# A change to a kernel

A Trainium2 kernel in raw Bass. Each change is traced through the code before it is run; then its result is given, and at the end why.

## The inputs

From the reference program:

~~~python
D_MODEL = 1024
BATCH = 1
SEQ = 512
DEPTH = 1
D_MIX = D_MODEL
M_HEADS = 4
M_HEAD_DIM = 128
D_MLSTM = M_HEADS * M_HEAD_DIM
D_GMLP = D_MIX - D_MLSTM
G_GROUPS = 4
G_DIM = D_GMLP // G_GROUPS
CHUNK = 128
CONV_K = 4
N_EXPERTS = 32
TOP_K = 4
D_FF = D_MODEL
SWIGLU_LIMIT = 7.0
SWIGLU_ALPHA = 1.702
MOE_BLOCK = 128
EPS = 1e-6
PROJ_SIZES = (D_MLSTM, D_MLSTM, D_MLSTM, D_MLSTM, M_HEADS, M_HEADS, D_GMLP, D_GMLP)
D_PROJ = sum(PROJ_SIZES)
kernel_name = "hybrid_mlstm_gmlp_moe"
_drawn_inputs = setup_inputs
def setup_inputs(seed: int = 0) -> dict:
    key = jax.random.key(seed)
    ks = jax.random.split(key, 24)
    nrm = lambda k, shape, s: jax.random.normal(k, shape, jnp.float32) * s
    L = DEPTH
    return {
        "x": nrm(ks[0], (BATCH, SEQ, D_MODEL), 1.0),
        "norm1_gain": 1.0 + nrm(ks[1], (L, D_MODEL), 0.05),
        "w_in": nrm(ks[2], (L, D_MODEL, D_PROJ), D_MODEL ** -0.5),
        "conv_qk": nrm(ks[3], (L, CONV_K, 2 * D_MLSTM), CONV_K ** -0.5),
        "b_igate": nrm(ks[4], (L, M_HEADS), 0.1),
        "b_fgate": jnp.linspace(3.0, 6.0, M_HEADS, dtype=jnp.float32)[None] + nrm(ks[5], (L, M_HEADS), 0.1),
        "mlstm_norm_gain": 1.0 + nrm(ks[6], (L, M_HEADS, M_HEAD_DIM), 0.05),
        "gmlp_ln_gain": 1.0 + nrm(ks[7], (L, D_GMLP), 0.05),
        "w_spatial": nrm(ks[8], (L, G_GROUPS, CHUNK, CHUNK), CHUNK ** -0.5),
        "b_spatial": 1.0 + nrm(ks[9], (L, G_GROUPS, CHUNK), 0.1),
        "gmlp_out_gain": 1.0 + nrm(ks[10], (L, D_GMLP), 0.05),
        "w_out": nrm(ks[11], (L, D_MIX, D_MODEL), D_MIX ** -0.5),
        "norm2_gain": 1.0 + nrm(ks[12], (L, D_MODEL), 0.05),
        "w_router": nrm(ks[13], (L, D_MODEL, N_EXPERTS), D_MODEL ** -0.5),
        "b_router": nrm(ks[14], (L, N_EXPERTS), 0.01),
        "w_up": nrm(ks[15], (L, N_EXPERTS, D_MODEL, 2 * D_FF), D_MODEL ** -0.5),
        "b_up": nrm(ks[16], (L, N_EXPERTS, 2 * D_FF), 0.02),
        "w_down": nrm(ks[17], (L, N_EXPERTS, D_FF, D_MODEL), D_FF ** -0.5),
        "b_down": nrm(ks[18], (L, N_EXPERTS, D_MODEL), 0.02),
        "final_gain": 1.0 + nrm(ks[19], (D_MODEL,), 0.05),
    }
def setup_inputs(seed=0):
    import zlib
    import numpy as np
    out = dict(_drawn_inputs(seed))
    spreads = {}
    factors = {'b_igate': 64.0, 'b_up': 6.246, 'b_down': 7.218}
    for name, (base, spread) in spreads.items():
        noise = np.random.default_rng([zlib.crc32(name.encode()), seed]).standard_normal(out[name].shape)
        drawn = base * np.exp(spread * noise) if base else spread * noise
        out[name] = __import__('jax').numpy.asarray(drawn.astype(out[name].dtype))
    for name, factor in factors.items():
        out[name] = (out[name] * factor).astype(out[name].dtype)
    return out
~~~

## The kernel

This version passes the check below. Parts that the changes do not touch are left out, as marked.

~~~python
import concourse.bass as bass
from concourse import mybir
from contextlib import ExitStack
f32 = mybir.dt.float32
f16 = mybir.dt.float16
i32 = mybir.dt.int32
u32 = mybir.dt.uint32
ALU = mybir.AluOpType
ACT = mybir.ActivationFunctionType
AXX = mybir.AxisListType.X
P = 128
T = 512
D = 1024
NT = T // P
NK = D // P
H = 4
HD = 128
DH = H * HD
NE = 32
TOPK = 4
BT = 32
NBMAX = T * TOPK // BT + NE
NROW = (T + BT) * H
YROW = (T * TOPK + BT) * H
QC = D // H
# ... lines 26 to 29 left out
def hybrid_layer(nc, x, norm1_gain, w_in, conv_qk, b_igate, b_fgate, mlstm_norm_gain, gmlp_ln_gain,
# ... lines 31 to 33 left out
    with ctx:
        def sb(name, shape, dt=f32):
            return ctx.enter_context(nc.sbuf_tensor(name, shape, dt))
        def sem(name):
            return ctx.enter_context(nc.semaphore(name))
# ... lines 39 to 44 left out
        W = [sb("W0", [P, WSZ]), sb("W1", [P, WSZ])]
# ... lines 46 to 51 left out
        ident = sb("ident", [P, P])
        n2g = sb("n2g", [P, NK])
        idx_tab = sb("idx_tab", [P, NBMAX], u32)
        gate_tab = sb("gate_tab", [P, NBMAX + 1])
        order_tab = sb("order_tab", [P, NE], i32)
        base_tab = sb("base_tab", [P, NE + 3], i32)
        idx_g = sb("idx_g", [P, 1], u32)
# ... lines 59 to 65 left out
        xg, xT, ysb = m(QC), m(QC), m(QC)
# ... lines 67 to 86 left out
        st = m(64)
        R = W[1]
# ... lines 89 to 100 left out
        G = R[:, 18456:24576]
# ... lines 102 to 108 left out
        n2row = [G[:, 2040:2552], G[:, 4620:5132]]
# ... lines 110 to 123 left out
        S = W[0][:, 2 * UPH:3 * UPH]
        xres = S[:, 0:4096].rearrange("p (c n) -> p c n", c=NT)
# ... lines 126 to 134 left out
        def r(n):
            off[0] += n
            return R[:, off[0] - n:off[0]]
# ... lines 138 to 140 left out
        gate = r(16).rearrange("p (c k) -> p c k", c=NT)
        gsum = r(4)
        grec = r(4)
        OH = r(512).rearrange("p (c k e) -> p c k e", c=NT, k=TOPK)
        OHD = r(512).rearrange("p (c k e) -> p c k e", c=NT, k=TOPK)
        Mk = r(128).rearrange("p (c e) -> p c e", c=NT)
        pos = r(128).rearrange("p (c e) -> p c e", c=NT)
        iota_i = r(96).bitcast(i32)
        iota_f = r(96)
        tokm_i = r(16).bitcast(i32)
        tokm = r(16)
        part_i = r(4).bitcast(i32)
        partf = r(4)
        ones = r(128)
        stri = r(128)
        tre = r(36)
        cnt = r(8)
        cnt_i = cnt.bitcast(i32)
        nbb = r(128 + NE)
# ... lines 160 to 169 stand in the diff
        lo16, hi16 = r(8).bitcast(f16), r(8).bitcast(f16)
        U16 = r(256).bitcast(f16).rearrange("p (a t) -> p a t", a=16)
        UT16 = r(256).bitcast(f16).rearrange("p (a t) -> p a t", a=16)
        G16 = r(768).bitcast(f16).rearrange("p (a g) -> p a g", a=16)
        Ug = r(512).rearrange("p (a t) -> p a t", a=16)
        tok_s, gate_s = r(48).bitcast(f16)[0:BT, :], r(96)[0:BT, :]
# ... lines 176 to 193 stand in the diff
        s_grp = sems("s_grp", 6)
        s_wo, s_xres = sem("s_wo"), sem("s_xres")
        s_const, s_gpart, s_gparte = sem("s_const"), sem("s_gpart"), sem("s_gparte")
        s_xsq, s_xs, s_xT, s_xTe = sem("s_xsq"), sem("s_xs"), sem("s_xT"), sem("s_xTe")
# ... lines 198 to 210 left out
        s_hT, s_hTe, s_out, s_h, s_h2, s_hs = (sem("s_hT"), sem("s_hTe"), sem("s_out"), sem("s_h"), sem("s_h2"),
                                              sem("s_hs"))
        s_nT, s_nTe, s_lg, s_lge = sem("s_nT"), sem("s_nTe"), sem("s_lg"), sem("s_lge")
# ... lines 214 to 226 stand in the diff
        m_u = sems("m_u", 4)
        m_z, m_gl, m_sg, m_lc, m_t, m_act, m_aT = (sem(n) for n in ("m_z", "m_gl", "m_sg", "m_lc", "m_t", "m_act",
                                                                   "m_aT"))
        m_yh = sem("m_yh")
        m_y, m_yb, m_ys, m_sc, m_is, m_ig = sem("m_y"), sem("m_yb"), sem("m_ys"), sem("m_sc"), sem("m_is"), sem("m_ig")
# ... lines 232 to 237 left out
            def link(ins):
                n[0] += 1
                ins.then_inc(ch[name], 1)
                eng.wait_ge(ch[name], n[0])
# ... lines 242 to 252 left out
        def load_bias_up(eng, par, e):
            src = b_up[0, e].rearrange("e (a j c) -> (e j) a c", j=H, c=128)
            eng.dma_start(bias_up[par][0:P:BT, :].rearrange("p (a c) -> p a c", c=128), src).then_inc(s_bu[par], 16)
        def load_bias_dn(eng, par, e):
            src = b_down[0, e].rearrange("e (j c) -> (e j) c", j=H)
            eng.dma_start(bias_dn[par][0:P:BT, :], src).then_inc(s_bd[par], 16)
        block = ctx.enter_context(nc.Block())
        @block.sync
        def _(sp):
# ... lines 262 to 277 left out
            sp.dma_start(yrow[0:T * TOPK * H, :].rearrange("(p r) (a n) -> p (r a) n", p=P, n=128),
                         yzero.unsqueeze(1).broadcast_to([P, T * TOPK * H * 2 // P, 128])).then_inc(s_yclear, 16)
            sp.wait_ge(s_proj, 24)
            for c in range(NT):
                sp.dma_start(xres[:, c, :], x[0, P * c:P * (c + 1), :]).then_inc(s_xres, 16)
            def first(par, n):
                load_piece(sp, par, n, slice(par, par + 1))
            first(0, 0)
            first(0, 1)
# ... lines 287 to 289 left out
            for n in range(2):
                sp.dma_start(n2row[n], norm2_gain[:, 512 * n:512 * (n + 1)].broadcast_to([P, 512])).then_inc(s_n2row, 16)
            first(1, 1)
            first(1, 4)
            sp.wait_ge(s_hTe, 2 * NT)
# ... lines 295 to 311 stand in the diff
            first(1, 3)
            with sp.Fori(1, NE // 2) as i:
                for par in range(2):
                    e = bass.ts(sp.value_load(order_tab[0:1, bass.ts(2 * i + par, 1)], min_val=0, max_val=NE - 1), 1)
                    done = sp.value_load(base_tab[0:1, bass.ts(2 * i + (par - 1), 1)], min_val=1, max_val=NBMAX - 1)
                    for n in range(6):
                        sp.wait_ge((*m_u, m_yh, m_y)[n], done)
# ... lines 319 to 330 left out
            done = sp.value_load(base_tab[0:1, NE - 1:NE], min_val=NE - 1, max_val=NBMAX - 2)
            plain = sp.value_load(base_tab[0:1, NE - 2:NE - 1], min_val=NE - 2, max_val=NBMAX - 3)
            sp.wait_ge(m_u[3], done)
# ... lines 334 to 336 left out
            for c in range(NT):
                rows = slice(P * H * TOPK * c, P * H * TOPK * (c + 1))
                sp.dma_start(yfin[:, c, :], yrow[rows, :].rearrange("(p r) n -> p (r n)", r=H * TOPK))\
# ... lines 340 to 342 left out
            sp.dma_start(grow, final_gain.rearrange("(a n) -> a n", a=1).broadcast_to([P, D])).then_inc(s_late, 16)
            sp.wait_ge(f_ready, 1)
            for c in range(NT):
                rows = slice(P * H * c, P * H * (c + 1))
# ... lines 347 to 352 left out
        def _(pool):
# ... lines 354 to 376 left out
            pool.affine_select(out=wspT.rearrange("p (g t) -> p g t", g=H), in_=wspT.rearrange("p (g t) -> p g t", g=H),
                               compare_op=ALU.is_ge, fill=0.0, base=0,
                               pattern=[[0, H], [1, P]], channel_multiplier=-1).then_inc(s_wspm, 1)
            def heads(c):
                pool.wait_ge(s_lsq, H * (c + 1))
                rstd(st[:, 24:28], HD, s_lr)
            def gate_in(c):
                pool.wait_ge(s_vsq, c + 1)
                rstd(st[:, 16 + c:17 + c], DH, s_vr)
            def gate_out(c):
                pool.wait_ge(s_hsq, c + 1)
                rstd(st[:, 20 + c:21 + c], DH, s_hsr)
# ... lines 389 to 394 left out
            pool.memset(misc[:, BIAS0:BIAS0 + 2 * (512 + QC)], 0.0).then_inc(s_bz, 1)
            pool.iota(iota_i, pattern=[[1, NBMAX]], base=0, channel_multiplier=0).then_inc(s_rc, 1)
            pool.iota(tokm_i, pattern=[[TOPK * P, NT], [1, TOPK]], base=-TOPK * T, channel_multiplier=TOPK)\
                .then_inc(s_rc, 1)
            pool.iota(part_i[:, 0:1], pattern=[[0, 1]], base=0, channel_multiplier=1).then_inc(s_rc, 1)
            pool.memset(ones, 1.0).then_inc(s_rc, 1)
            pool.memset(ones16, 1.0).then_inc(s_rc, 1)
            pool.memset(zrow, 0.0).then_inc(s_rc, 1)
            link(pool.memset(stri, 1.0))
            link(pool.affine_select(out=stri, in_=stri, compare_op=ALU.is_gt, fill=0.0, base=0,
                                    pattern=[[1, P]], channel_multiplier=-1))
            pool.tensor_copy(stri16, stri).then_inc(s_rc, 1)
            link(pool.memset(tre, 1.0))
            pool.affine_select(out=tre, in_=tre, compare_op=ALU.is_gt, fill=0.0, base=0,
                               pattern=[[1, 36]], channel_multiplier=-1).then_inc(s_rc, 1)
            pool.wait_ge(s_rc, 8)
            pool.dma_start(hsrow[T * H:NROW, :], zrow).then_inc(s_trash, 16)
            for c in range(NT):
                pool.wait_ge(s_h2, c + 1)
                rstd(st[:, 40 + c:41 + c], D, s_hr)
# ... lines 415 to 424 stand in the diff
                    .then_inc(m_xg, 16)
            def scatter(g):
                pool.tensor_copy(idx_s[:], idx_y[:, bass.ts(g, 1)]).then_inc(m_is, 1)
# ... lines 428 to 430 left out
                pool.indirect_dma_start(out=yrow, out_offset=bass.IndirectOffsetOnAxis(ap=idx_s[:, 0:1], axis=0),
                                        in_=ysb, in_offset=None).then_inc(m_sc, 16)
            def scatter_add(g):
                pool.tensor_copy(idx_s[:], idx_tab[:, bass.ts(g, 1)]).then_inc(m_is, 1)
                pool.wait_ge(m_is, g + 1)
                pool.wait_ge(m_ys, g + 1)
# ... lines 437 to 448 stand in the diff
            gather(3)
            pool.wait_ge(s_ytab, 1)
            pool.wait_ge(s_yclear, 16)
            scatter(0)
            with pool.Fori(4, add_from + 3) as g:
                pool.wait_ge(m_xT, g)
                pool.nop(nofuse=True)
                gather(g)
# ... lines 457 to 459 left out
            with pool.If_lt(pool.to_reg(add_from + 2), pool.to_reg(total)):
                with pool.Fori(add_from + 3, total + 1) as g:
                    pool.wait_ge(m_xT, g)
                    pool.nop(nofuse=True)
                    gather(g)
# ... lines 465 to 467 left out
            for back in (2, 1):
                g = pool.value_load(base_tab[0:1, NE + back:NE + back + 1], min_val=NE - back, max_val=NBMAX - 1 - back)
                pool.wait_ge(m_sc, 16 * g)
                pool.nop(nofuse=True)
# ... lines 472 to 478 stand in the diff
                pool.wait_ge(f_sq, c + 1)
                rstd(st_f[:, c:c + 1], D, f_r)
        @block.scalar
        def _(act):
# ... lines 483 to 489 left out
            for c in range(NT):
                act.wait_ge(s_tile[c], 16)
                act.activation(qkT[:, 2 * c:2 * c + 2, :], xin[:, c, :].rearrange("p (a n) -> p a n", a=2), ACT.Square,
                               accum_out=st[:, c:c + 1]).then_inc(s_xsq, 1)
            act.dma_start(bg[:, 0:4], b_igate.broadcast_to([P, H])).then_inc(s_gb, 16)
            act.dma_start(bg[:, 4:8], b_fgate.broadcast_to([P, H])).then_inc(s_gb, 16)
            act.dma_start(lng, gmlp_ln_gain.broadcast_to([P, DH])).then_inc(s_small, 16)
            act.dma_start(rb, b_router.broadcast_to([P, NE])).then_inc(s_small, 16)
# ... lines 498 to 534 left out
            def squares_vg(c):
                act.wait_ge(s_vnm, c + 1)
                after_squares()
                act.activation(vsqj, vg[:, c, :], ACT.Square, bias=st[:, 12 + c:13 + c],
                               accum_out=st[:, 16 + c:17 + c]).then_inc(s_vsq, 1)
                squares[0] = (s_vsq, c + 1)
            def squares_gating(c):
                act.wait_ge(s_hg, c + 1)
                after_squares()
                act.activation(vsqj, hcat[:, c, DH:D], ACT.Square, accum_out=st[:, 20 + c:21 + c]).then_inc(s_hsq, 1)
# ... lines 545 to 553 left out
            def squares_heads(c):
                act.wait_ge(s_xc, c + 1)
                after_squares()
                for h in range(H):
                    act.activation(vsqj[:, HD * h:HD * (h + 1)], hcat[:, c, HD * h:HD * (h + 1)], ACT.Square,
                                   accum_out=st[:, 24 + h:25 + h]).then_inc(s_lsq, 1)
                squares[0] = (s_lsq, H * (c + 1))
            def squares_h(c):
# ... lines 562 to 564 left out
                act.activation(sq1k, xres[:, c, :], ACT.Square, accum_out=st[:, 40 + c:41 + c]).then_inc(s_h2, 1)
                act.wait_ge(s_hr, c + 1)
                act.wait_ge(s_hpre, 2 * c + 2)
                act.activation(HS[:, c % 2, :], HS[:, c % 2, :], ACT.Copy, scale=st[:, 40 + c:41 + c]).then_inc(s_hs, 1)
                act.wait_ge(s_hs, c + 1)
                rows = slice(P * H * c, P * H * (c + 1))
                act.dma_start(hsrow[rows, :].rearrange("(p j) n -> p (j n)", j=H), HS[:, c % 2, :])\
                    .then_inc(s_rowst[c % 2], 16)
                act.dma_start(hres[rows, :].rearrange("(p j) n -> p (j n)", j=H), xres[:, c, :]).then_inc(s_hst, 16)
# ... lines 574 to 588 left out
            act.activation(gate, gate, ACT.Exp).then_inc(s_ex, 1)
            act.wait_ge(s_ug, 1)
            act.activation(G32, G16, ACT.Copy).then_inc(s_g32, 1)
            act.wait_ge(s_tab, 1)
            total = act.value_load(base_tab[0:1, NE:NE + 1], min_val=NE, max_val=NBMAX - 1)
# ... lines 594 to 602 left out
        def _(dve):
# ... lines 604 to 607 left out
            def x_norm(c):
                dve.wait_ge(s_xr, c + 1)
                V.tensor_scalar(xin[:, c, :], xin[:, c, :], st[:, c:c + 1], None, ALU.mult).then_inc(s_xs, 1)
# ... lines 611 to 634 left out
            V.scalar_tensor_tensor(lf.rearrange("p (c h) -> p c h", c=NT), gf[:, :, 4:8], 0.0, gtmp,
                                   ALU.min, ALU.subtract).then_inc(s_lf, 1)
# ... lines 637 to 652 left out
            def gates_rows():
# ... lines 654 to 677 left out
                V.tensor_tensor(Qq[3], negM, bT, ALU.subtract).then_inc(s_q, 1)
# ... lines 679 to 694 left out
            def vg_mean(c):
                dve.wait_ge(s_pev, 17 + 2 * c)
                V.tensor_scalar(st[:, 12 + c:13 + c], st[:, 8 + c:9 + c], -1.0 / DH, None, ALU.mult).then_inc(s_vnm, 1)
# ... lines 698 to 725 left out
            def numerators(c):
                if c >= 1:
                    dve.wait_ge(s_hm, c)
                for h in range(H):
# ... lines 730 to 734 left out
                    else:
# ... lines 736 to 739 left out
                        V.tensor_tensor(ND[:, h, :], ND[:, h, :], b[:, 0:129], ALU.add).then_inc(s_nd, 1)
                dve.wait_ge(s_nd, H * (c + 1))
            def heads_norm(c):
# ... lines 743 to 750 left out
                V.tensor_tensor(hc, hc, neg.unsqueeze(2).broadcast_to([P, H, HD]), ALU.add).then_inc(s_xc, 1)
# ... lines 752 to 765 left out
            def residual(c, n):
# ... lines 767 to 770 left out
                V.tensor_tensor(xres[:, c, s], B[n][:], xres[:, c, s], ALU.add).then_inc(s_h, 1)
# ... lines 772 to 775 left out
            def second_gain(c, n):
                if n == 0:
                    if c >= 2:
                        dve.wait_ge(s_rowst[c % 2], 16)
# ... lines 780 to 785 left out
                ins.then_inc(s_hpre, 1)
# ... lines 787 to 792 left out
            def top_experts(c):
# ... lines 794 to 801 left out
                link(V.tensor_tensor(OH[:, c], iota_f[:, 0:NE].unsqueeze(1).broadcast_to([P, TOPK, NE]),
                                     idxf[:, c, :].unsqueeze(2).broadcast_to([P, TOPK, NE]), ALU.is_equal))
                link(V.tensor_reduce(Mk[:, c, :], OH[:, c].rearrange("p k e -> p e k"), AXX, ALU.add))
                V.tensor_copy(Mk16[:, c, :], Mk[:, c, :]).then_inc(s_mk, 1)
# ... lines 806 to 818 left out
            for c in range(NT):
# ... lines 820 to 830 left out
                if c == 0:
                    dve.wait_ge(s_rc, 8)
                    V.tensor_copy(iota_f, iota_i)
                    V.tensor_copy(iota16, iota_i)
                    V.tensor_copy(tokm, tokm_i)
                    V.tensor_copy(spread16, ident[0:BT, 0:BT].unsqueeze(1).broadcast_to([BT, H, BT]))
                    V.tensor_copy(spread, ident[0:BT, 0:BT].unsqueeze(1).broadcast_to([BT, H, BT]))
                    V.tensor_scalar(part_i[:, 1:2], part_i[:, 0:1], 5, None, ALU.logical_shift_right)
                    link(V.tensor_scalar(part_i[:, 2:3], part_i[:, 0:1], 31, None, ALU.bitwise_and))
                    link(V.tensor_copy(partf[:, 1:3], part_i[:, 1:3]))
# ... lines 841 to 899 stand in the diff
            V.tensor_copy(base_tab[:, 0:NE + 1], B[7][:, 0:NE + 1])
            V.tensor_scalar(base_tab[:, NE + 1:NE + 2], B[7][:, NE:NE + 1], -1.0, None, ALU.add)
            V.tensor_scalar(base_tab[:, NE + 2:NE + 3], B[7][:, NE:NE + 1], -2.0, None, ALU.add)
            link(V.tensor_copy(order_tab[:], B[7][:, 64:64 + NE]))
            dve.wait_ge(s_spread, 1)
            V.tensor_scalar(rowf, B[4][:, 0:NBMAX], 0.0, partf[:, 2:3], ALU.is_equal, ALU.mult)
            link(V.tensor_scalar(tok_i, B[4][:, 0:NBMAX], float(T * TOPK), None, ALU.add))
            link(V.tensor_scalar(tok_i, tok_i, 2, 2, ALU.logical_shift_right, ALU.logical_shift_left))
# ... lines 908 to 919 stand in the diff
                dve.wait_ge(s_spread, 2)
                V.tensor_copy(gate_tab[:, 1:NBMAX + 1], B[6][:, 0:NBMAX]).then_inc(s_gtab, 1)
                dve.wait_ge(s_gtab, 1)
            def block_front(g, par, lead):
                glu, lin = z[:, 0:256], z[:, 256:512]
                if lead:
                    dve.wait_ge(m_aT, g)
                dve.wait_ge(m_u[3], g + 1)
                V.tensor_tensor(z, B[0][:], bias_up[par], ALU.add).then_inc(m_z, 1)
# ... lines 929 to 932 left out
                V.scalar_tensor_tensor(lin, lin, 1.0, glu, ALU.add, ALU.mult).then_inc(m_t, 1)
                dve.wait_ge(m_t, g + 1)
                dve.wait_ge(m_sg, g + 1)
# ... lines 936 to 942 stand in the diff
                V.tensor_tensor(ysb, B[5][:, 0:QC], bias_dn[par], ALU.add).then_inc(m_yb, 1)
                dve.wait_ge(m_yb, g + 1)
                V.tensor_scalar(ysb, ysb, gate_tab[:, bass.ts(g, 1)], None, ALU.mult).then_inc(m_ys, 1)
            def act_turn(g, lead):
                if lead:
                    dve.wait_ge(m_y, g)
# ... lines 949 to 955 stand in the diff
            def expert(par, i, first, last):
                dve.wait_ge(s_bu[par], 16 * i + 16)
                dve.nop(nofuse=True)
                V.stream_shuffle(bias_up[par], bias_up[par], [0] * BT).then_inc(s_buc, 1)
                dve.wait_ge(s_buc, 2 * i + (par + 1))
                dve.nop(nofuse=True)
                lead = not isinstance(first, int)
                block_front(first, par, lead)
                act_turn(first, lead)
                if lead:
                    block_out(first, 1 - par)
                else:
                    gates_done()
                dve.wait_ge(s_bd[par], 16 * i + 16)
                dve.nop(nofuse=True)
                V.stream_shuffle(bias_dn[par], bias_dn[par], [0] * BT).then_inc(s_bdc, 1)
                dve.wait_ge(s_bdc, 2 * i + (par + 1))
                dve.nop(nofuse=True)
                with dve.If_lt(dve.to_reg(first + 1), dve.to_reg(last)):
                    with dve.Fori(first + 1, last) as g:
                        block_front(g, par, True)
                        act_turn(g, True)
                        block_out(g, par)
            def base(e):
                return dve.value_load(base_tab[0:1, bass.ts(e, 1)], min_val=1, max_val=NBMAX - 1)
            expert(0, 0, 0, base(1))
            expert(1, 0, base(1), base(2))
            with dve.Fori(1, NE // 2) as i:
                for par in range(2):
                    expert(par, i, base(2 * i + par), base(2 * i + par + 1))
            block_out(dve.value_load(base_tab[0:1, NE:NE + 1], min_val=NE, max_val=NBMAX - 1), 1)
            def sums(c):
                dve.wait_ge(f_rows[c], 32)
                link(V.tensor_tensor(yfin[:, c, 0:2 * D], yfin[:, c, 0:2 * D], yfin[:, c, 2 * D:4 * D], ALU.add))
                link(V.tensor_tensor(yfin[:, c, 0:D], yfin[:, c, 0:D], yfin[:, c, D:2 * D], ALU.add))
            def add_residual(c):
                dve.wait_ge(s_tile[c], 32)
                V.tensor_tensor(hfin[:, c, :], hfin[:, c, :], yfin[:, c, 0:D], ALU.add).then_inc(f_sum, 1)
# ... lines 994 to 1006 left out
        def _(pe):
            mm = nc.tensor.matmul
# ... lines 1009 to 1019 left out
            nc.tensor.transpose(B[5][:, 0:60], rows_src, ident[0:60, 0:60]).then_inc(s_rT, 1)
# ... lines 1021 to 1041 left out
            for f in range(8):
# ... lines 1043 to 1049 left out
                if f == 1:
                    pe.wait_ge(s_lf, 1)
                    pe.wait_ge(s_const, 6)
                    mm(B[5][:, 0:16], tri, lf, start=True, stop=True).then_inc(s_btok, 1)
# ... lines 1054 to 1059 left out
                if f == 6:
                    pe.wait_ge(s_q, 1)
                    picks = ident[:].rearrange("p (q n) -> p q n", q=4)[:, :, 0:H]
# ... lines 1063 to 1131 left out
            def router(c):
                if c >= 1:
                    pe.wait_ge(s_nTe, 2 * c)
                for hf in range(2):
                    pe.wait_ge(s_h, 2 * c + hf + 1)
                    for k in range(4):
                        ins = nc.tensor.transpose(B[4 + hf][:, P * k:P * (k + 1)],
                                                  xres[:, c, P * (4 * hf + k):P * (4 * hf + k + 1)], ident[:])
# ... lines 1140 to 1142 left out
                for k in range(NK):
                    if k % 4 == 0:
                        pe.wait_ge(s_nTe, 2 * c + k // 4 + 1)
                    ins = mm(B[6][:, 0:NE], hnT[:, c % 2, k, :], wr[:, k, :], start=(k == 0), stop=(k == NK - 1))
# ... lines 1147 to 1152 left out
            for c in range(NT):
# ... lines 1154 to 1161 left out
                elif c == 2:
# ... lines 1163 to 1166 left out
            pe.wait_ge(s_wo, 16)
            for c in range(NT):
                project_out(c)
            router(NT - 1)
# ... lines 1171 to 1192 stand in the diff
                ins.then_inc(s_tabs, 1)
            def spread_table(n, sp, small, bank):
# ... lines 1195 to 1211 stand in the diff
                    pe.wait_ge(m_z, g)
                for k in range(NK):
                    if loaded is not None and k % 2 == 0:
                        pe.wait_ge(s_w[par][k // 2], loaded)
                        pe.nop(nofuse=True)
                    for j in range(H):
                        ins = mm(B[0][BT * j:BT * (j + 1), :].rearrange("p (g h c) -> p g h c", g=2, h=2),
                                 xT[:, BT * k:BT * (k + 1)], up(par)[:, k, :, :, P * j:P * (j + 1)],
# ... lines 1220 to 1225 stand in the diff
                for q in range(NK):
                    if loaded is not None and q % 4 == 0:
                        pe.wait_ge(s_w[par][4 + q // 4], loaded)
                        pe.nop(nofuse=True)
                    for j in range(H):
                        ins = mm(B[5][BT * j:BT * (j + 1), 0:QC], aT[:, BT * q:BT * (q + 1)],
                                 down(par)[:, q, QC * j:QC * (j + 1)], start=(q == 0), stop=(q == NK - 1))
                    if q % 4 == 3:
                        ins.then_inc(m_yh if q == 3 else m_y, 1)
            def expert(par, i, first, last):
                lead = not isinstance(first, int)
                block_up(first, par, lead, 16 * i + 16)
# ... lines 1238 to 1252 stand in the diff
                    expert(par, i, base(2 * i + par), base(2 * i + par + 1))
            total = pe.value_load(base_tab[0:1, NE:NE + 1], min_val=NE, max_val=NBMAX - 1)
            block_down(total, 1, 16 * (NE // 2))
# ... lines 1256 to 1258 left out
_OUTS = [((1, T, D), "float32")]
# ... lines 1260 to 1276 left out
~~~

## The check

Each version is built for the chip and then run in the instruction-level simulator with its race detector on. The run must end, and the outputs must be finite and agree with the reference within bounds. A version can fail by a data race, a semaphore race, a deadlock, NaN or inf, wrong values, a read of memory that it has not written, or a refusal by the build. The simulator fills memory that was never written with NaN and refuses most reads of bytes that still belong to an earlier tile. The race detector takes semaphore waits and drains, with what follows from them, as order. Queue order serves between TensorE's matmuls and transposes, except in the row-tile case below; on another engine it does not order a compute instruction's write after an earlier compute instruction's read, whatever the distance. It also counts as data races, when nothing orders them, two engines on one PSUM bank and 32-partition quadrant, reads included; two matmuls from different row tiles of one tiling mode into one bank and quadrant; and two Pool instructions in which different Q7 cores both read or both write the same 16 partitions, the cores being counted from each operand's start partition. A wait on an engine's compute instruction covers its earlier compute instructions. Most reads of SBUF or PSUM bytes last written under another tensor's name are refused, padding included.

## Change 1, to the kernel above

~~~diff
--- before.py
+++ after.py
@@ -160,10 +160,10 @@
         bbs = r(36)
         expb = r(128)
         late = r(4)
-        before = r(36)
+        before, heavier, turnb, turn = r(36), r(32), r(32), r(4)
         behind, atp = r(36), r(36)
         dest = r(16)
-        lo, hi = r(16), r(16)
+        lo, hi, hi_r = r(16), r(16), r(16)
         Mk16 = r(64).bitcast(f16).rearrange("p (c e) -> p c e", c=NT)
         ones16, stri16 = r(64).bitcast(f16), r(64).bitcast(f16)
         iota16 = r(48).bitcast(f16)
@@ -176,18 +176,16 @@
         spread16 = r(64).bitcast(f16)[0:BT, :].rearrange("p (j t) -> p j t", j=H)
         spread = r(128)[0:BT, :].rearrange("p (j t) -> p j t", j=H)
         G32 = R[:, 14360:15896].rearrange("p (a g) -> p a g", a=16)
-        rk0 = r(4)
-        F0 = r(128).rearrange("p (c t) -> p c t", c=NT)
-        F16 = r(256).bitcast(f16).rearrange("p (c j t) -> p c j t", c=NT, j=H)
-        trash0 = r(4)
+        gain_q = R[:, 15896:16152]
+        rk = R[:, 16152:16176]
+        pick = [R[:, 16176:16304].rearrange("p (c t) -> p c t", c=NT), r(128).rearrange("p (c t) -> p c t", c=NT)]
         rowf = r(96)
         tok_i = r(96).bitcast(i32)
         zrow = r(256)
         assert off[0] <= 14336
         B = [ctx.enter_context(nc.psum_tensor(f"B{i}", [P, 512], f32)) for i in range(8)]
         s_tile = sems("s_tile", NT)
-        s_late_e, s_before, s_place, s_atp, s_order = (sem("s_late_e"), sem("s_before"), sem("s_place"), sem("s_atp"),
-                                                       sem("s_order"))
+        s_place, s_atp, s_order = sem("s_place"), sem("s_atp"), sem("s_order")
         s_gb, s_gtab, s_small_tab, s_spread, s_g32 = (sem("s_gb"), sem("s_gtab"), sem("s_small_tab"), sem("s_spread"),
                                                       sem("s_g32"))
         s_rows, s_wg, s_small, s_late = sem("s_rows"), sem("s_wg"), sem("s_small"), sem("s_late")
@@ -214,13 +212,14 @@
         s_rowst = sems("s_rowst", 2)
         s_trash = sem("s_trash")
         s_rc, s_v8, s_ex = sem("s_rc"), sem("s_v8"), sem("s_ex")
-        s_mk, s_cnt, s_nbb, s_bb, s_ug, s_tabs, s_tab = (sem("s_mk"), sem("s_cnt"), sem("s_nbb"), sem("s_bb"),
-                                                                sem("s_ug"), sem("s_tabs"), sem("s_tab"))
+        s_mk, s_cnt, s_bb, s_ug, s_tabs, s_tab = (sem("s_mk"), sem("s_cnt"), sem("s_bb"), sem("s_ug"), sem("s_tabs"),
+                                                  sem("s_tab"))
         s_w = [sems(f"s_w{par}_", 6) for par in range(2)]
+        s_ranked, s_rank = sem("s_ranked"), sem("s_rank")
         s_yclear = sem("s_yclear")
         f_rows = s_grp[0:NT]
         s_n2row, s_ytab = sem("s_n2row"), sem("s_ytab")
-        s_hpre, s_f16, s_fidx, s_hst = sem("s_hpre"), sem("s_f16"), sem("s_fidx"), sem("s_hst")
+        s_hpre, s_hst, s_pick, s_picked = sem("s_hpre"), sem("s_hst"), sem("s_pick"), sem("s_picked")
         s_bu, s_bd = sems("s_bu", 2), sems("s_bd", 2)
         s_bz, s_buc, s_bdc = sem("s_bz"), sem("s_buc"), sem("s_bdc")
         m_xg, m_xT = sem("m_xg"), sem("m_xT")
@@ -295,17 +294,19 @@
             first(0, 5)
             sp.wait_ge(s_out, 2 * NT)
             first(0, 2)
+            first(0, 3)
             sp.wait_ge(s_bz, 1)
             for par in range(2):
                 load_bias_up(sp, par, slice(par, par + 1))
                 load_bias_dn(sp, par, slice(par, par + 1))
-            first(0, 3)
-            sp.wait_ge(m_xg, 16)
-            sp.wait_ge(s_hst, 16 * NT)
-            first(0, 4)
-            first(1, 0)
             sp.wait_ge(s_lge, NT)
             first(1, 5)
+            for c in range(2):
+                sp.wait_ge(s_rowst[c], 16 * (NT // 2))
+            first(1, 0)
+            sp.wait_ge(s_hst, 16 * NT)
+            sp.wait_ge(s_picked, 2)
+            first(0, 4)
             sp.wait_ge(s_gtab, 1)
             sp.wait_ge(s_trash, 16)
             first(1, 2)
@@ -415,10 +416,12 @@
             for c in range(2):
                 pool.wait_ge(s_rowst[c], 16 * (NT // 2))
             pool.wait_ge(s_trash, 16)
+            pool.wait_ge(s_tab, 1)
+            total = pool.value_load(base_tab[0:1, NE:NE + 1], min_val=NE, max_val=NBMAX - 1)
+            add_from = pool.value_load(base_tab[0:1, NE - 2:NE - 1], min_val=NE - 2, max_val=NBMAX - 3)
             def gather(g):
-                if not isinstance(g, int) or g > 0:
-                    pool.tensor_copy(idx_g[:], idx_tab[:, bass.ts(g, 1)]).then_inc(m_ig, 1)
-                pool.wait_ge(m_ig, g + 1)
+                pool.tensor_copy(idx_g[:], idx_tab[:, bass.ts(g, 1)]).then_inc(m_ig, 1)
+                pool.wait_ge(m_ig, g - 1)
                 pool.nop(nofuse=True)
                 pool.indirect_dma_start(out=xg, out_offset=None, in_=hsrow,
                                         in_offset=bass.IndirectOffsetOnAxis(ap=idx_g[:, 0:1], axis=0))\
@@ -437,12 +440,6 @@
                 pool.nop(nofuse=True)
                 pool.indirect_dma_start(out=hres, out_offset=bass.IndirectOffsetOnAxis(ap=idx_s[:, 0:1], axis=0),
                                         in_=ysb, in_offset=None, compute_op=ALU.add).then_inc(m_sc, 16)
-            gather(0)
-            pool.wait_ge(s_tab, 1)
-            total = pool.value_load(base_tab[0:1, NE:NE + 1], min_val=NE, max_val=NBMAX - 1)
-            add_from = pool.value_load(base_tab[0:1, NE - 2:NE - 1], min_val=NE - 2, max_val=NBMAX - 3)
-            pool.wait_ge(m_xT, 1)
-            gather(1)
             pool.wait_ge(m_xT, 2)
             gather(2)
             pool.wait_ge(m_xT, 3)
@@ -472,7 +469,7 @@
                 scatter_add(g)
             pool.wait_ge(m_sc, 16 * total)
             pool.nop(nofuse=True)
-            pool.wait_ge(m_xg, 16 * total + 16)
+            pool.wait_ge(m_xg, 16 * g)
             pool.nop(nofuse=True)
             pool.memset(idx_s[:], 0).then_inc(f_ready, 1)
             for c in range(NT):
@@ -841,59 +838,88 @@
                     link(V.tensor_scalar(partf[:, 3:4], partf[:, 1:2], float(T * TOPK * H), None, ALU.add))
                     V.tensor_scalar(partf[:, 2:3], partf[:, 2:3], float(H), None, ALU.mult)
                     link(V.tensor_copy(partf[:, 0:1], part_i[:, 0:1]))
-                    V.tensor_scalar(late[:, 1:2], partf[:, 0:1], 1.5, None, ALU.is_gt)
+                    link(V.tensor_scalar(late[:, 1:2], partf[:, 0:1], 1.5, 4096.0, ALU.is_lt, ALU.mult))
+                    V.tensor_tensor(late[:, 1:2], late[:, 1:2], partf[:, 0:1], ALU.subtract)
                     link(V.tensor_scalar(expb, ones, partf[:, 0:1], None, ALU.mult))
-                    link(V.tensor_scalar(partf[:, 0:1], partf[:, 1:2], float(T * H), None, ALU.add))
+                    for j in range(H):
+                        q = slice(BT * j, BT * (j + 1))
+                        for n in range(2):
+                            V.tensor_copy(gain_q[q, P * n:P * (n + 1)].rearrange("p (m r i) -> p m r i", m=2, r=2),
+                                          n2row[n][q, :].rearrange("p (m j i r) -> p j m r i", m=2, j=H, r=2)[:, j])
             top_experts(NT - 1)
             V.tensor_tensor(gate, v8[:, :, 0:TOPK], v8[:, :, 0:1].broadcast_to([P, NT, TOPK]), ALU.subtract)\
                 .then_inc(s_v8, 1)
             dve.wait_ge(s_cnt, 1)
-            ranks0 = B[2][:, 0:NT * NE].rearrange("p (c e) -> p c e", c=NT)[:, :, 0]
-            link(V.scalar_tensor_tensor(rk0, ranks0, 1.0, Mk[:, :, 0], ALU.add, ALU.mult))
-            link(V.tensor_tensor(F0, iota_f[:, 1:BT + 1].unsqueeze(1).broadcast_to([P, NT, BT]),
-                                 rk0.unsqueeze(2).broadcast_to([P, NT, BT]), ALU.is_equal))
-            V.tensor_tensor(F16, F0.unsqueeze(2).broadcast_to([P, NT, H, BT]),
-                            tokm.rearrange("p (c k) -> p c k", c=NT)[:, :, 0:1].unsqueeze(3)
-                            .broadcast_to([P, NT, H, BT]), ALU.mult).then_inc(s_f16, 1)
-            link(V.tensor_scalar(cnt_i[0:NE, 1:2], B[0][0:NE, 0:1], float(BT - 1), None, ALU.add))
+            ranks = B[2][:, 0:NT * NE].rearrange("p (c e) -> p c e", c=NT)
+            lanes = iota_f[:, 1:BT + 1].unsqueeze(1).broadcast_to([P, NT, BT])
+            roots = st[:, 40:44].unsqueeze(2).broadcast_to([P, NT, BT])
+            def picks(n, place):
+                link(V.tensor_tensor(pick[n], lanes, place.unsqueeze(2).broadcast_to([P, NT, BT]), ALU.is_equal))
+                V.tensor_tensor(pick[n], pick[n], roots, ALU.mult).then_inc(s_pick, 1)
+            link(V.scalar_tensor_tensor(rk[:, 0:4], ranks[:, :, 0], 1.0, Mk[:, :, 0], ALU.add, ALU.mult))
+            picks(0, rk[:, 0:4])
+            link(V.tensor_scalar(cnt_i[0:NE, 1:2], B[1][0:NE, 64:65], float(BT - 1), None, ALU.add))
             link(V.tensor_scalar(cnt_i[0:NE, 2:3], cnt_i[0:NE, 1:2], 5, None, ALU.logical_shift_right))
             link(V.tensor_scalar(cnt[0:NE, 4:5], cnt_i[0:NE, 2:3], 1.0, None, ALU.max))
-            link(V.tensor_scalar(late[0:NE, 0:1], cnt[0:NE, 4:5], 1.0, late[0:NE, 1:2], ALU.is_equal, ALU.mult))
-            V.tensor_scalar(nbb[0:NE, P:P + NE], ones[0:NE, 0:NE], late[0:NE, 0:1], None, ALU.mult).then_inc(s_nbb, 1)
+            link(V.tensor_scalar(late[0:NE, 0:1], cnt[0:NE, 4:5], float(NE), late[0:NE, 1:2], ALU.mult, ALU.add))
+            V.tensor_scalar(nbb[0:NE, P:P + NE], ones[0:NE, 0:NE], late[0:NE, 0:1], None, ALU.mult).then_inc(s_ranked, 1)
             link(V.tensor_scalar(nbb[0:NE, 0:P], ones[0:NE, :], cnt[0:NE, 4:5], None, ALU.mult))
-            dve.wait_ge(s_fidx, 1)
-            link(V.tensor_scalar(trash0[:, 0:1], B[7][:, 0:1], 0.0, partf[:, 2:3], ALU.is_equal, ALU.mult))
-            V.scalar_tensor_tensor(idx_g[:], B[7][:, 0:1], partf[:, 0:1], trash0[:, 0:1], ALU.add, ALU.add)\
-                .then_inc(m_ig, 1)
-            dve.wait_ge(s_late_e, 1)
-            link(V.scalar_tensor_tensor(before[0:NE, 0:NE], B[5][0:NE, 0:NE], late[0:NE, 0:1], tre[0:NE, 0:NE],
-                                        ALU.subtract, ALU.add))
-            V.tensor_scalar(before[0:NE, 0:NE], before[0:NE, 0:NE], 0.0, 1.0, ALU.max, ALU.min).then_inc(s_before, 1)
+            dve.wait_ge(s_picked, 1)
+            link(V.tensor_tensor(xg, B[3][:, 0:QC], gain_q, ALU.mult))
+            V.transpose(xT, xg).then_inc(m_xT, 1)
+            dve.wait_ge(s_rank, 1)
+            V.tensor_scalar(heavier[0:NE, 0:NE], B[5][0:NE, 0:NE], late[0:NE, 0:1], None, ALU.is_lt).then_inc(s_ranked, 1)
+            link(V.tensor_tensor(OHD, OH, ranks.unsqueeze(2).broadcast_to([P, NT, TOPK, NE]), ALU.mult))
+            dve.wait_ge(s_rank, 2)
+            rank = B[5][0:NE, 64:65]
+            V.tensor_scalar(turn[0:NE, 0:1], rank, 2.0, -1.0, ALU.mult, ALU.add)
+            V.tensor_scalar(turn[0:NE, 1:2], rank, -2.0, 2.0 * NE - 2.0, ALU.mult, ALU.add)
+            link(V.tensor_scalar(turn[0:NE, 2:3], rank, NE - 1.5, 2.0 * NE, ALU.is_gt, ALU.mult))
+            link(V.scalar_tensor_tensor(turn[0:NE, 3:4], turn[0:NE, 0:1], turn[0:NE, 1:2], turn[0:NE, 2:3],
+                                        ALU.min, ALU.add))
+            V.tensor_scalar(turnb[0:NE, 0:NE], ones[0:NE, 0:NE], turn[0:NE, 3:4], None, ALU.mult).then_inc(s_ranked, 1)
+            link(V.tensor_reduce(dest, OHD, AXX, ALU.add))
+            dve.wait_ge(s_rank, 3)
+            V.tensor_scalar(before[0:NE, 0:NE], B[5][0:NE, 128:128 + NE], turn[0:NE, 3:4], None, ALU.is_gt)\
+                .then_inc(s_ranked, 1)
+            link(V.scalar_tensor_tensor(rk[:, 4:8], ranks[:, :, 1], 1.0, Mk[:, :, 1], ALU.add, ALU.mult))
+            V.tensor_scalar(rk[:, 16:17], B[1][:, 96:97], BT + 0.5, None, ALU.is_gt)
+            link(V.scalar_tensor_tensor(rk[:, 8:12], rk[:, 0:4], -float(BT), rk[:, 4:8], ALU.add, ALU.subtract))
+            link(V.scalar_tensor_tensor(rk[:, 12:16], rk[:, 8:12], rk[:, 16:17], rk[:, 4:8], ALU.mult, ALU.add))
+            picks(1, rk[:, 12:16])
+            desti, hii = lo.bitcast(i32), hi.bitcast(i32)
+            link(V.tensor_copy(desti, dest))
+            link(V.tensor_scalar(hii, desti, 5, None, ALU.logical_shift_right))
+            link(V.tensor_scalar(desti, desti, 31, None, ALU.bitwise_and))
+            V.tensor_copy(hi_r, hii)
+            link(V.tensor_copy(lo16, desti))
             dve.wait_ge(s_bb, 1)
             link(V.tensor_copy(bbs[:, 0:NE], B[1][:, 0:NE]))
-            link(V.scalar_tensor_tensor(pos, bbs[:, 0:NE].unsqueeze(1).broadcast_to([P, NT, NE]), float(BT),
-                                        B[2][:, 0:128].rearrange("p (c e) -> p c e", c=NT), ALU.mult, ALU.add))
-            link(V.tensor_tensor(OHD, OH, pos.unsqueeze(2).broadcast_to([P, NT, TOPK, NE]), ALU.mult))
+            link(V.tensor_tensor(OHD, OH, bbs[:, 0:NE].unsqueeze(1).unsqueeze(1).broadcast_to([P, NT, TOPK, NE]),
+                                 ALU.mult))
             link(V.tensor_reduce(dest, OHD, AXX, ALU.add))
-            desti = lo.bitcast(i32)
-            link(V.tensor_copy(desti, dest))
-            hii = hi.bitcast(i32)
-            link(V.tensor_scalar(hii, desti, 5, None, ALU.logical_shift_right))
-            link(V.tensor_scalar(desti, desti, 31, None, ALU.bitwise_and))
-            V.tensor_copy(hi16, hii)
-            link(V.tensor_copy(lo16, desti))
+            link(V.tensor_tensor(hi16, dest, hi_r, ALU.add))
             slots = iota16[:, 0:BT].unsqueeze(1).broadcast_to([P, 16, BT])
             blocks = iota16.unsqueeze(1).broadcast_to([P, 16, NBMAX])
             lo_b, hi_b = lo16.unsqueeze(2).broadcast_to([P, 16, BT]), hi16.unsqueeze(2).broadcast_to([P, 16, NBMAX])
+            V.tensor_tensor(G16, blocks, hi_b, ALU.is_equal).then_inc(s_ug, 1)
             link(V.tensor_tensor(U16, slots, lo_b, ALU.is_equal))
-            V.tensor_tensor(UT16, U16, tokm.unsqueeze(2).broadcast_to([P, NT * TOPK, BT]), ALU.mult)
-            V.tensor_tensor(G16, blocks, hi_b, ALU.is_equal).then_inc(s_ug, 1)
-            dve.wait_ge(m_xg, 16)
-            V.transpose(xT, xg).then_inc(m_xT, 1)
+            V.tensor_tensor(UT16, U16, tokm.unsqueeze(2).broadcast_to([P, NT * TOPK, BT]), ALU.mult).then_inc(s_ug, 1)
             dve.wait_ge(s_place, 1)
             link(V.tensor_copy(late[0:NE, 2:3], B[6][0:NE, 0:1]))
             V.tensor_scalar(behind[0:NE, 0:NE + 1], iota_f[0:NE, 0:NE + 1], late[0:NE, 2:3], None, ALU.is_gt)
             V.tensor_scalar(atp[0:NE, 0:NE], iota_f[0:NE, 0:NE], late[0:NE, 2:3], None, ALU.is_equal).then_inc(s_atp, 1)
+            dve.wait_ge(s_ex, 1)
+            link(V.tensor_reduce(gsum, gate, AXX, ALU.add))
+            link(V.reciprocal(grec, gsum))
+            link(V.tensor_tensor(gate, gate, grec.unsqueeze(2).broadcast_to([P, NT, TOPK]), ALU.mult))
+            V.tensor_tensor(Ug.rearrange("p (c k) t -> p c k t", c=NT), U16.rearrange("p (c k) t -> p c k t", c=NT),
+                            gate.unsqueeze(3).broadcast_to([P, NT, TOPK, BT]), ALU.mult).then_inc(s_ug, 1)
+            dve.wait_ge(s_picked, 2)
+            V.tensor_tensor(xg, B[3][:, QC:2 * QC], gain_q, ALU.mult).then_inc(s_pick, 1)
+            dve.wait_ge(s_pick, 3)
+            dve.wait_ge(m_u[3], 1)
+            V.transpose(xT, xg).then_inc(m_xT, 1)
             dve.wait_ge(s_tabs, 1)
             V.tensor_copy(tok_s, B[3][0:BT, 0:NBMAX]).then_inc(s_small_tab, 1)
             dve.wait_ge(s_order, 1)
@@ -908,12 +934,6 @@
             V.scalar_tensor_tensor(idx_tab[:], tok_i, partf[:, 1:2], rowf, ALU.add, ALU.add).then_inc(s_tab, 1)
             link(V.tensor_scalar(rowf, rowf, partf[:, 3:4], None, ALU.add))
             V.scalar_tensor_tensor(idx_y, B[4][:, 0:NBMAX], float(H), rowf, ALU.mult, ALU.add).then_inc(s_ytab, 1)
-            dve.wait_ge(s_ex, 1)
-            link(V.tensor_reduce(gsum, gate, AXX, ALU.add))
-            link(V.reciprocal(grec, gsum))
-            link(V.tensor_tensor(gate, gate, grec.unsqueeze(2).broadcast_to([P, NT, TOPK]), ALU.mult))
-            V.tensor_tensor(Ug.rearrange("p (c k) t -> p c k t", c=NT), U16.rearrange("p (c k) t -> p c k t", c=NT),
-                            gate.unsqueeze(3).broadcast_to([P, NT, TOPK, BT]), ALU.mult).then_inc(s_ug, 1)
             def gates_done():
                 dve.wait_ge(s_tabs, 2)
                 V.tensor_copy(gate_s, B[7][0:BT, 0:NBMAX]).then_inc(s_small_tab, 1)
@@ -936,7 +956,8 @@
                 V.tensor_tensor(glu.rearrange("p (m r i) -> p m i r", m=2, r=4),
                                 lin.rearrange("p (m i r) -> p m i r", m=2, r=4),
                                 sg.rearrange("p (m i r) -> p m i r", m=2, r=4), ALU.mult).then_inc(m_act, 1)
-                x_turn(g + 1)
+                if lead:
+                    x_turn(g + 1)
             def block_out(g, par):
                 dve.wait_ge(m_y, g)
                 dve.wait_ge(m_is, g)
@@ -949,7 +970,7 @@
                 dve.wait_ge(m_act, g + 1)
                 V.transpose(aT, z[:, 0:256]).then_inc(m_aT, 1)
             def x_turn(g):
-                dve.wait_ge(m_xg, 16 * g + 16)
+                dve.wait_ge(m_xg, 16 * (g - 1))
                 V.transpose(xT, xg).then_inc(m_xT, 1)
             V.memset(ysb, 0.0).then_inc(m_yb, 1)
             dve.wait_ge(m_yb, 1)
@@ -1171,22 +1192,41 @@
             pe.wait_ge(s_rc, 8)
             pe.wait_ge(s_mk, NT)
             for c in range(NT):
-                mm(B[0][0:NE, 0:1], Mk16[:, c, :], ones16[:, 0:1], start=(c == 0), stop=(c == NT - 1))
-            for c in range(NT):
                 for d in range(c + 1):
-                    ins = mm(B[2][:, NE * c:NE * (c + 1)], stri16 if d == c else ones16, Mk16[:, d, :],
-                             start=(d == 0), stop=(d == c))
+                    mm(B[2][:, NE * c:NE * (c + 1)], stri16 if d == c else ones16, Mk16[:, d, :],
+                       start=(d == 0), stop=(d == c))
+            for c in range(NT):
+                mm(B[1][0:NE, 64:65], Mk16[:, c, :], ones16[:, 0:1], start=(c == 0), stop=(c == NT - 1))
+            for c in range(NT):
+                ins = mm(B[1][:, 96:97], ones16, Mk16[:, c, 0:1], start=(c == 0), stop=(c == NT - 1))
             ins.then_inc(s_cnt, 1)
-            pe.wait_ge(s_f16, 1)
-            for c in range(NT):
-                ins = mm(B[7][:, 0:1], F16[:, c].rearrange("p j t -> p (j t)"), ones16[:, 0:1],
-                         start=(c == 0), stop=(c == NT - 1))
-            ins.then_inc(s_fidx, 1)
-            pe.wait_ge(s_nbb, 1)
-            mm(B[5][0:NE, 0:NE], nbb[0:NE, P:P + NE], ident[0:NE, 0:NE], start=True, stop=True).then_inc(s_late_e, 1)
-            pe.wait_ge(s_before, 1)
-            mm(B[1][:, 0:NE], nbb[0:NE, 0:P], before[0:NE, 0:NE], start=True, stop=True).then_inc(s_bb, 1)
-            mm(B[6][0:NE, 0:1], before[0:NE, 0:NE], ones[0:NE, 0:1], start=True, stop=True).then_inc(s_place, 1)
+            def pick_rows(n):
+                pe.wait_ge(s_pick, n + 1)
+                for c in range(NT):
+                    quarters = xres[:, c, :].rearrange("p (m j i r) -> p j m r i", m=4, j=H, r=2)
+                    for j in range(H):
+                        ins = mm(B[3][BT * j:BT * (j + 1), QC * n:QC * (n + 1)]
+                                 .rearrange("p (m r i) -> p m r i", m=4, r=2), pick[n][:, c, :], quarters[:, j],
+                                 start=(c == 0), stop=(c == NT - 1))
+                ins.then_inc(s_picked, 1)
+            def late_rows():
+                pe.wait_ge(s_ranked, 1)
+                mm(B[5][0:NE, 0:NE], nbb[0:NE, P:P + NE], ident[0:NE, 0:NE], start=True, stop=True).then_inc(s_rank, 1)
+            def place_ranks():
+                pe.wait_ge(s_ranked, 2)
+                mm(B[5][0:NE, 64:65], heavier[0:NE, 0:NE], ones[0:NE, 0:1], start=True, stop=True).then_inc(s_rank, 1)
+            def place_turns():
+                pe.wait_ge(s_ranked, 3)
+                mm(B[5][0:NE, 128:128 + NE], turnb[0:NE, 0:NE], ident[0:NE, 0:NE], start=True, stop=True)\
+                    .then_inc(s_rank, 1)
+            def bases():
+                pe.wait_ge(s_ranked, 4)
+                mm(B[1][:, 0:NE], nbb[0:NE, 0:P], before[0:NE, 0:NE], start=True, stop=True).then_inc(s_bb, 1)
+                mm(B[6][0:NE, 0:1], before[0:NE, 0:NE], ones[0:NE, 0:1], start=True, stop=True).then_inc(s_place, 1)
+            def order():
+                pe.wait_ge(s_atp, 1)
+                mm(B[7][:, 0:NE + 1], nbb[0:NE, 0:P], behind[0:NE, 0:NE + 1], start=True, stop=True)
+                mm(B[7][:, 64:64 + NE], expb[0:NE, :], atp[0:NE, 0:NE], start=True, stop=True).then_inc(s_order, 1)
             def table(U, G, bank):
                 for a in range(NT * TOPK):
                     ins = mm(B[bank][0:BT, 0:NBMAX], U[:, a, :], G[:, a, :], start=(a == 0), stop=(a == NT * TOPK - 1))
@@ -1195,17 +1235,17 @@
                 pe.wait_ge(s_small_tab, n)
                 mm(B[bank][:, 0:NBMAX], sp.rearrange("p j t -> p (j t)"), small, start=True, stop=True)\
                     .then_inc(s_spread, 1)
-            pe.wait_ge(s_ug, 1)
-            table(UT16, G16, 3)
-            pe.wait_ge(s_atp, 1)
-            mm(B[7][:, 0:NE + 1], nbb[0:NE, 0:P], behind[0:NE, 0:NE + 1], start=True, stop=True)
-            mm(B[7][:, 64:64 + NE], expb[0:NE, :], atp[0:NE, 0:NE], start=True, stop=True).then_inc(s_order, 1)
-            spread_table(1, spread16, tok_s, 4)
-            def gates():
-                pe.wait_ge(s_ug, 2)
-                pe.wait_ge(s_g32, 1)
-                table(Ug, G32, 7)
-                spread_table(2, spread, gate_s, 6)
+            def between(k):
+                if k == 0:
+                    place_ranks()
+                elif k == 1:
+                    place_turns()
+                elif k == 2:
+                    bases()
+                elif k == 4:
+                    pick_rows(1)
+            pick_rows(0)
+            late_rows()
             def block_up(g, par, before, loaded):
                 pe.wait_ge(m_xT, g + 1)
                 if before:
@@ -1220,6 +1260,8 @@
                                  start=(k == 0), stop=(k == NK - 1))
                     if k % 2 == 1:
                         ins.then_inc(m_u[k // 2], 1)
+                    if not before:
+                        between(k)
             def block_down(g, par, loaded):
                 pe.wait_ge(m_aT, g)
                 pe.wait_ge(m_yb, g)
@@ -1238,15 +1280,25 @@
                 if lead:
                     block_down(first, 1 - par, 16 * i + 16 * par)
                 else:
-                    gates()
+                    tables()
+                    last = base(1)
                 with pe.If_lt(pe.to_reg(first + 1), pe.to_reg(last)):
                     with pe.Fori(first + 1, last) as g:
                         block_up(g, par, True, None)
                         block_down(g, par, 16 * i + 16)
             def base(e):
                 return pe.value_load(base_tab[0:1, bass.ts(e, 1)], min_val=1, max_val=NBMAX - 1)
-            pe.wait_ge(s_tab, 1)
-            expert(0, 0, 0, base(1))
+            def tables():
+                pe.wait_ge(s_ug, 2)
+                table(UT16, G16, 3)
+                order()
+                spread_table(1, spread16, tok_s, 4)
+                pe.wait_ge(s_ug, 3)
+                pe.wait_ge(s_g32, 1)
+                table(Ug, G32, 7)
+                spread_table(2, spread, gate_s, 6)
+                pe.wait_ge(s_tab, 1)
+            expert(0, 0, 0, None)
             expert(1, 0, base(1), base(2))
             with pe.Fori(1, NE // 2) as i:
                 for par in range(2):
~~~

### Trace

1. Hunks in order.
- Scratch: `heavier`, `turnb`, `turn`, `hi_r` and `pick[1]` come from `r()`. `gain_q`, `rk` and `pick[0]` sit at fixed R offsets 15896 to 16304. `rk0`, `F0`, `F16`, `trash0` go.
- Semaphores: `s_ranked`, `s_rank`, `s_pick`, `s_picked` arrive. `s_nbb`, `s_before`, `s_late_e`, `s_f16`, `s_fidx` go.
- SP: piece order changes. (1,0) waits on `s_rowst`, (0,4) on `s_hst` and `s_picked` 2.
- Pool: gathers 0 and 1 go; `m_ig` counts g-1; the final `m_xg` wait is 16*g.
- DVE: `gain_q` copies, picks, rank and turn arithmetic, tables reordered, `x_turn` only under `lead`, waiting on 16*(g-1).
- PE: counts move to B[1] columns 64 and 96. `pick_rows` writes B[3], rank products go to B[5], and the work is interleaved into block 0's `block_up` through `between(k)`. Tables follow that block.

2. Space. Removed: 4+128+256+4 = 392 words. Added by `r()`: 32+32+4+16+128 = 212. The assertion on 14336 only gets looser. `gain_q` starts at 15896, where G32 ends, and `pick[0]` ends at 16304, below 16384. Earlier tenants of 15896 to 16304 are in left-out lines.

3. Gather counts. `gather(2)` raises `m_ig` to 1 and waits for 1. Block 1's `x_turn(2)` waits `m_xg` 16, which gather 2 gives. Middle, g=10: `m_ig` 9, and `x_turn(10)` waits 144 after nine gathers (2 to 10). Last: gathers 2 to total number total-1; `x_turn(total)` waits 16*(total-1). The final Pool wait uses g from the last `back`=1 trip, `base_tab[NE+1]` = total-1. These agree.

4. `m_xT`: the first pick gives 1, the second 2, and `x_turn(2)` gives 3. `gather(2)` waits 2 and `gather(3)` waits 3, so `xg` is free each time. The DVE write of `xg` for block 1 follows the transpose counted by `m_xT`; is that write after read ordered? DVE later waits `s_picked` 2, and PE's `block_up(0)` waited `m_xT` 1 before issuing `pick_rows(1)`, so the transpose is covered.

5. Order of experts. `late` = 32*blocks - p, plus 4096 for p of 0 and 1. Rank 0 goes to expert 0 and rank 1 to expert 1. Turns: r=0 gives -1, r=1 gives 1, r=15 gives 29, r=16 gives 30, r=30 gives 2, r=31 gives min(61,0)+64 = 64. All are distinct, and the first two are experts 0 and 1. If expert 0 exceeds 32 tokens, `picks(1)` takes rank-32 of expert 0, otherwise expert 1's ranks. The arithmetic serves both cases.

6. Pick values. `quarters` maps feature 256m+64j+2i+r to quadrant j, column (m,r,i), and `gain_q` uses the same split of each 512 columns. Each column group j has its own quadrant, so the `start` of one j does not clear another's bits. Operands stay within three free dimensions and outputs are fp32.

7. Overwrites by weight pieces. `xres` is piece (0,4), assuming UPH is 8192; its load waits for `s_picked` 2 and `s_hst`. `n2row` is under piece (1,5). Its load waits `s_lge` NT; the incrementing line is left out, but if DVE raises it, the fourth increment covers the c==0 copies. `gain_q` is under (1,3), loaded after `s_gtab`, which DVE raises after its last use.

8. Deadlock question. PE block 0 stops inside `between(0)`, `(1)`, `(2)` and `(4)` for `s_ranked` 2, 3, 4 and `s_pick` 2. DVE reaches each of these from `s_rank` 1, 2, 3, issued by `late_rows`, `place_ranks` and `place_turns`. DVE's `m_u[3]` wait for 1 comes after `picks(1)` and `s_ug` 3, so PE can finish k=7. No cycle appears.

9. Bank B[1]. PE writes columns 64 and 96 before `s_cnt`. Then `bases()` waits `s_ranked` 4 and issues `mm(B[1][:, 0:NE], ...)` over all 128 partitions. Is every DVE access of B[1] before that fourth increment? DVE raises it on `V.tensor_scalar(before[0:NE, 0:NE], ...)`. Two instructions later comes `V.tensor_scalar(rk[:, 16:17], B[1][:, 96:97], BT + 0.5, None, ALU.is_gt)`. This read follows the increment and is not covered by it. PE's path to `bases()` holds no later DVE wait: `between(2)` follows k=2, whose other waits are `s_w` from loads. On the other side, DVE waits `s_bb` only after the read. So a TensorE write and a VectorE read in one bank and all four quadrants are unordered. Different columns do not help: the Trainium skill's PSUM page states the hazard by bank and quadrant, disjoint columns included.

10. The `link` of `rk[:, 4:8]` between them delays DVE and holds nothing on PE. That link's own wait is on DVE's chain semaphore. The suspicion of step 9 therefore stands.

11. Bank B[3]. DVE's first read, `xg` from `B[3][:, 0:QC]`, precedes the increment that brings `s_pick` to 2, which `pick_rows(1)` awaits; closed. The second read, `V.tensor_tensor(xg, B[3][:, QC:2 * QC], ...)`, raises `s_pick` to 3, and only DVE waits for 3. On PE, `tables()` waits `s_ug` 2, raised well before that read, then `table(UT16, G16, 3)` writes `B[3][0:32, 0:96]`. That is bank 3, quadrant 0, again unordered with the read. PE's waits between `pick_rows(1)` and the table are only for weight piece 3. A second race.

12. B[5]: `rank` is read before `s_ranked` 3, and the turn product waits for 3; the read of columns 128 up precedes the next B[5] writer, block 0's down product after `m_aT`. B[2] has no PE writer after the counts in the printed lines. B[6] column 0 is read before `s_atp`, which `order()` awaits before the later table work.

13. Weighing: counts, ordering and values trace cleanly. B[1] is met first, in block 0's up product at k=2, with B[3] after it. Neither depends on routing data. The forecast is that the race detector reports a PSUM bank conflict between TensorE and VectorE, on B[1] or else on B[3].

Verdict before the run: it fails with a data race (chance of passing: 4 in 100).

### Result

The version failed with a data race.

~~~text
PsumBankConflict: PSUM bank conflict (core 0): DVE READ(B1) and the earlier PE WRITE(B1) both use PSUM bank 1, partitions 0-31, and nothing orders them: the earlier instruction is PE instruction #564 and engine DVE is only synchronized with PE instructions through #559.
Prior Instruction I-2792 :  PE Matmult wait:S[s_ranked]>=4 out=[dt.float32@B1_set:[[512, 128], [1, 32]]] in=[dt.float32@W1_set+10460:[[24576, 32], [1, 32]], dt.float32@W1_set+10132:[[24576, 32], [1, 128]]] start_tensor_calc=True stop_tensor_calc=True tile_size=(32, 128) tile_position=(0, 0)  update:S[s_bb]++1
Current Instruction I-1539 : DVE TensorScalarPtr wait:S[chain_dve]>=124 out=[dt.float32@W1_set+16168:[[24576, 128], [1, 1]]] in=[dt.float32@B1_set+96:[[512, 128], [1, 1]], 32.5] op0=AluOpType.is_gt reverse0=False op1=AluOpType.bypass reverse1=False apply_transpose=False is_tensor_scalar_addr=False is_scalar_tensor_tensor=False is_tensor_tensor_scan=False negate_second_output=False 
~~~

## Trying a fix

Step 9 found it: I-1539 is DVE's read of `B[1][:, 96:97]`; PE #564 (I-2792), waiting `s_ranked>=4`, is the product in `bases()`. Step 11's B[3] table needs `s_pick` 3. Likewise `table(Ug, G32, 7)` must await `s_tab`, after the `base_tab` and `order_tab` reads of B[7].

~~~diff
--- before.py
+++ after.py
@@ -881,8 +881,8 @@
             link(V.tensor_reduce(dest, OHD, AXX, ALU.add))
             dve.wait_ge(s_rank, 3)
+            V.tensor_scalar(rk[:, 16:17], B[1][:, 96:97], BT + 0.5, None, ALU.is_gt)
             V.tensor_scalar(before[0:NE, 0:NE], B[5][0:NE, 128:128 + NE], turn[0:NE, 3:4], None, ALU.is_gt)\
                 .then_inc(s_ranked, 1)
             link(V.scalar_tensor_tensor(rk[:, 4:8], ranks[:, :, 1], 1.0, Mk[:, :, 1], ALU.add, ALU.mult))
-            V.tensor_scalar(rk[:, 16:17], B[1][:, 96:97], BT + 0.5, None, ALU.is_gt)
             link(V.scalar_tensor_tensor(rk[:, 8:12], rk[:, 0:4], -float(BT), rk[:, 4:8], ALU.add, ALU.subtract))
             link(V.scalar_tensor_tensor(rk[:, 12:16], rk[:, 8:12], rk[:, 16:17], rk[:, 4:8], ALU.mult, ALU.add))
@@ -1291,7 +1291,9 @@
             def tables():
                 pe.wait_ge(s_ug, 2)
+                pe.wait_ge(s_pick, 3)
                 table(UT16, G16, 3)
                 order()
                 spread_table(1, spread16, tok_s, 4)
+                pe.wait_ge(s_tab, 1)
                 pe.wait_ge(s_ug, 3)
                 pe.wait_ge(s_g32, 1)
~~~

The fourth `s_ranked` increment now follows the B[1] read, and the two PE waits close the B[3] and B[7] reads. DVE reaches `s_pick` 3 from `pick_rows(1)` and `s_tab` from `order()` and `spread_table(1, ...)`, all issued before the respective wait, so no cycle arises. No count or space total changes. The remaining risk is a later fault, likely in overlays or engines whose lines are left out. Chance of passing: 77 in 100.

The patched version passed the check.

The run confirms that no reported conflict remains; no run tested the three edits separately, and the patched version was not run on a chip. The patch cures the fault. It keeps all of the change's interleaving, but the slot table now waits for the second picked rows and the gate table for `s_tab`. That second wait covers more than the B[7] reads: DVE's B[4] work up to `idx_tab` precedes it too.

## Why change 1 failed

The Trainium skill's PSUM page judges a conflict by bank and 32-partition quadrant, disjoint columns included, so a DVE read meant to precede PE's next write of the same bank and quadrant must come before an increment for which PE has waited by then.

The passing kernel sent its token counts to `B[0]`, and in its printed table code the only DVE read of `B[1]` followed `dve.wait_ge(s_bb, 1)`. PE's gate table waited for `s_tab`, and for an `s_ug` increment raised after the `B[7]` reads.

The result on a chip could be harmed: that page measures that colliding reads mostly return wrong data, with error status 1004. Whether these two short accesses overlap on a given run is timing (not run).

The trace in hindsight. Step 9 decided it, with the very pair in the message. Step 5 says that rank 0 goes to expert 0 and rank 1 to expert 1; that is false in general. Expert 0 gets 4096 + 32*blocks and expert 1 gets 4095 + 32*blocks, so expert 1 takes rank 0 whenever it has more blocks, and then its blocks come first while `picks(0)` and the first weights are still expert 0's. Step 13's statement that ordering and values trace cleanly is false for the same reason. The race does not depend on this, and the patch leaves it unchanged; the pass speaks only for the checked inputs.

Step 11 holds as well: the code leaves its `B[3]` pair unordered, though no message confirms it, and the patched version closes it with the wait for `s_pick` 3. The trace left out `B[7]`: the change raises `s_ug` to 3 before DVE copies `base_tab` and `order_tab` out of that bank. No message shows that pair either; the patched version orders it through `s_tab`.

Step 7 assumed `UPH` and the writer of `s_lge`; step 2 left earlier tenants open. The pass of the patched version speaks for both in the simulator.

To carry over. When a change packs several small products into one PSUM bank or moves a semaphore increment earlier, list every access of that bank by the other engine that shares a 32-partition quadrant with the next write, whatever columns they use. Check that each is ordered with that write: one meant to come first must be covered by a wait that the writer has passed, and one meant to come after must wait for the write.
